# A change to a kernel

A Trainium2 kernel in raw Bass. Each change is traced through the code before it is run; then its result is given, and at the end why.

## The inputs

From the reference program:

~~~python
D_MODEL = 1024
BATCH = 1
SEQ = 256
DEPTH = 2
CHUNK = 64
HG_HEADS = 4
HG_DK = 128
HG_W = HG_HEADS * HG_DK
RET_HEADS = 4
RET_DK = 128
RET_DV = 256
RET_QK = RET_HEADS * RET_DK
RET_V = RET_HEADS * RET_DV
ML_HEADS = 4
ML_DK = 128
ML_DV = 256
ML_QK = ML_HEADS * ML_DK
ML_V = ML_HEADS * ML_DV
CONV_W = 4
D_FF = 4 * D_MODEL
EPS = 1e-6
GATE_CAP = 15.0
ROPE_BASE = 10000.0
N_EVEN = (DEPTH + 1) // 2
N_ODD = DEPTH // 2
EVEN_IN = 4 * HG_W + 2 * RET_QK + 2 * RET_V
EVEN_OUT = HG_W + RET_V
ODD_IN = 2 * ML_QK + 2 * ML_V + 2 * ML_HEADS
DEPTH_2 = 1
N_HEADS_ATTN = 8
HEAD_DIM = 64
ATTN_WIDTH = N_HEADS_ATTN * HEAD_DIM
MOBA_BLOCK = 256
MOBA_TOPK = 3
Q_CHUNK = 32
ROPE_THETA = 500000.0
ROT_DIM = HEAD_DIM // 4
CONV_WIDTH = 512
CONV_K = 3
N_BRANCH = 2
IN_COLS = 3 * ATTN_WIDTH + 3 * CONV_WIDTH + N_BRANCH * D_MODEL
N_GROUPS = 4
EXPERTS_PER_GROUP = 8
N_EXPERTS = N_GROUPS * EXPERTS_PER_GROUP
TOPK_IN_GROUP = 2
D_EXPERT = 512
MOE_BLOCK = 128
N_MOD = 6
def setup_inputs(seed=0):
    out = dict(first_inputs(seed))
    for name, value in second_inputs(seed + 1).items():
        if name != "x":
            out[name + "_2"] = value
    return out
def setup_inputs(seed=0):
    import zlib
    import numpy as np
    out = dict(_drawn_inputs(seed))
    spreads = {}
    factors = {'hg_lower_bound': 2.865,
     'od_conv_b': 6.742,
     'b_ada_2': 5.265,
     'g_norm1_2': 8.0,
     'g_norm2_2': 35.877,
     'g_q_2': 64.0,
     'g_k_2': 64.0,
     'conv_b_2': 64.0,
     'b_rg_2': 64.0,
     'b_re_2': 64.0,
     'w_pa_2': 3.709}
    for name, (base, spread) in spreads.items():
        noise = np.random.default_rng([zlib.crc32(name.encode()), seed]).standard_normal(out[name].shape)
        drawn = base * np.exp(spread * noise) if base else spread * noise
        out[name] = __import__('jax').numpy.asarray(drawn.astype(out[name].dtype))
    for name, factor in factors.items():
        out[name] = (out[name] * factor).astype(out[name].dtype)
    return out
~~~

## The kernel

This version passes the check below. Parts that the changes do not touch are left out, as marked.

~~~python
from contextlib import ExitStack
import numpy as np
import concourse.bass as bass
from concourse import mybir
F32 = mybir.dt.float32
ALU = mybir.AluOpType
ACT = mybir.ActivationFunctionType
AX = mybir.AxisListType
P = 128
T = 256
TT = T // P
D = 1024
KT = D // P
FF = 4096
EPS = 1e-6
NB = 512
CH = 64
HG_H, HG_D = 4, 128
RV_H, RV_D = 4, 256
QK = 128
AH, AD = 8, 64
NE, NG, EG, DE = 32, 4, 8, 512
GCAP = 15.0
# ... lines 24 to 46 stand in the diff
C_NEG = C_CAU + P
# ... lines 48 to 50 left out
C_ONE = C_FIRST + 8
C_PLACE = C_ONE + P
C_KEEP = C_PLACE + 64
M_LEV = 0
M_DEC = M_LEV + 8 * P
M_CS = M_DEC + 4 * 3 * P
M_END = M_CS + 4 * 64
R_G = 0
R_CW = 32
R_CB = 64
R_G1, R_G2 = 72, 80
R_CW2 = 88
R_CB2 = 100
R_C = 104
# ... lines 65 to 67 left out
Y_BLOCKS = [B_EV_OUT + EV_OUT - 1, B_MLP0 + MLP_B - 1, B_OD_OUT + OD_OUT - 1, B_MLP1 + MLP_B - 1]
NGRP = FF // NB
# ... lines 70 to 77 stand in the diff
def shape_constants():
    i = np.arange(P)
    s, t = i[:, None], i[None, :]
    keep = np.zeros((P, C_KEEP), np.float32)
# ... lines 82 to 90 left out
    half = 8
    inv = (500000.0 ** (-np.arange(0, 2 * half, 2, dtype=np.float32) / np.float32(2 * half))).astype(np.float32)
    ang = (pos[:, None] * inv[None, :]).astype(np.float32)
    for tt in range(TT):
# ... lines 95 to 107 left out
        at = M_DEC + h * 3 * P
# ... lines 109 to 114 left out
    for tt in range(TT):
# ... lines 116 to 118 left out
def block_program(nc, A, out, dump=None):
    ctx = ExitStack()
    with ctx:
        sems = {}
        def sem(name):
            if name not in sems:
                sems[name] = ctx.enter_context(nc.semaphore(name))
            return sems[name]
# ... lines 127 to 130 left out
        X = sb("x_rows", P, TT, D)
        XN = sb("xn_rows", P, TT, D)
        HT = sb("h_cols", P, KT, T)
        PR = sb("proj_rows", P, TT, 10 * NB)
        W = sb("weights", P, SLOTS, BW)
        AR = sb("arena", P, 14592)
        GA = sb("ga_rows", P, 2, D)
        CK = sb("constants", P, C_KEEP)
        GC = sb("g_cols", P, R_END)
        BC = sb("b_ada_cols", P, 48)
        MC = sb("mod_cols", P, 4, KT)
        GM = sb("gain_cols", P, 2, KT)
        ST = sb("stats", P, 256)
# ... lines 144 to 148 left out
        PS = ctx.enter_context(nc.psum_tensor("PS", [P, 8, NB], F32))
        GB = PR[:, 0, 0:D]
        def ar(at, *shape):
            n = int(np.prod(shape))
            v = AR[:, at:at + n]
            if len(shape) == 1:
                return v
            names = "abcd"[:len(shape)]
            return v.rearrange(f"p ({' '.join(names)}) -> p {' '.join(names)}",
                               **{c: k for c, k in zip(names[:-1], shape[:-1])})
        K1 = 1024
# ... lines 160 to 173 left out
        HB = ar(4 * K1, 2 * K1)
# ... lines 175 to 185 left out
        BGT = ar(9 * K1 + 16, 4, T)
        YBT = ar(10 * K1 + 16, 4, T)
        YAT = ar(11 * K1 + 16, 4, T)
        YA = ar(12 * K1 + 16, 2, 512)
        MT = ar(0, 8, T)
# ... lines 191 to 196 stand in the diff
        H2R = ar(0, TT, D)
        XG = ar(2 * K1, KT, P)
# ... lines 199 to 208 left out
        CS = ST[:, 104:112]
        IDN = CK[:, C_ID:C_ID + P]
        ONE = CK[:, C_ONE:C_ONE + P]
        def colb(ap, n):
            return ap.unsqueeze(2).to_broadcast([P, ap.shape[1], n])
# ... lines 214 to 218 left out
        def rounds(eng):
            eng.wait_ge(sem("rounds"), 1)
            return eng.value_load(RNDS[0:1, 0:1], min_val=1, max_val=T // CAP)
        def slot_of(b):
            return b % SLOTS
        def fulls(b):
            return 16 * (b // SLOTS + 1)
        def n_type(w, at):
            return w[:, bass.ds(at, NB)].rearrange("(k p) n -> p k n", p=P)
        def k_type(w, at):
            return w[bass.ds(at, NB), :].rearrange("(k p) n -> p k n", p=P)
        def wn(s):
            return W[:, s, :].rearrange("p (k n) -> p k n", k=KT)
# ... lines 232 to 235 left out
        def _(sp):
            def load(b, src):
                s = slot_of(b)
                if b >= SLOTS:
# ... lines 240 to 249 stand in the diff
                w1, w2 = A["mlp_w1"][l], A["mlp_w2"][l]
                load(base, n_type(w1, 0))
                load(base + 1, n_type(w1, NB))
                load(base + 2, k_type(w2, 0))
                with sp.Fori(0, (NGRP - 2) // 2) as i:
                    for c in range(4):
                        b = base + 3 + c
                        s = slot_of(b)
                        sp.wait_ge(sem("block_used"), i * 4 + (b - SLOTS + 1))
                        g = 1 + c // 2
# ... lines 260 to 271 stand in the diff
            for b in range(IN2):
                load(B_IN2 + b, n_type(A["w_in_2"][0], b * NB))
            load(B_PA, k_type(A["w_pa_2"][0], 0))
            load(B_PB, k_type(A["w_pb_2"][0], 0))
            for b in range(WO):
                load(B_WO + b, k_type(A["w_o_2"][0], b * NB))
            w1f = A["w1_2"][0].rearrange("e d f -> (e d) f")
# ... lines 279 to 290 stand in the diff
                        else:
# ... lines 292 to 297 stand in the diff
                  .then_inc(sem("out_stored"), 16)
            sp.wait_ge(sem("out_stored"), 32)
            if dump is not None:
                sp.dma_start(dump, X[:, :, :]).then_inc(sem("out_stored"), 16)
                sp.wait_ge(sem("out_stored"), 48)
# ... lines 303 to 320 stand in the diff
                if n >= 2:
# ... lines 322 to 344 stand in the diff
            def quad(bank, srcs):
# ... lines 346 to 348 left out
            def transpose_stream(n):
                for q in range(4):
                    tt, half = q // 2, q % 2
                    if half == 0:
                        pe.wait_ge(sem("xn_ready"), 2 * n + tt + 1)
# ... lines 354 to 397 stand in the diff
            nc.tensor.transpose(PS[:, 1, 0:48], AR[0:48, P:2 * P], IDN[0:48, 0:48])\
# ... lines 399 to 407 stand in the diff
            last.then_inc(sem("hg_qT_raw"), 1)
            proj_block(B_EV_IN + 2)
# ... lines 410 to 449 left out
            for tt in range(TT):
                for h in range(4):
# ... lines 452 to 454 left out
                    if tt:
# ... lines 456 to 462 stand in the diff
# ... lines 463 to 486 left out
            def mixed_T(srcs, evac_name, ready, base, first_bank_wait=None):
                for q, (tt, col, wv) in enumerate(srcs):
# ... lines 489 to 491 left out
                    quad(4 + q % 4, [PR[:, tt, col + j * P:col + (j + 1) * P] for j in range(4)])\
# ... lines 493 to 501 stand in the diff
            pe.wait_ge(sem("mix_T"), 6)
            for i in range(EV_OUT):
                last = out_block(B_EV_OUT + i, YT, 4 * i, i == 0, i == EV_OUT - 1)
            def mlp(l, base, norm):
                transpose_stream(norm)
                pe.wait_ge(sem("hT_ready"), 4 * norm + 4)
                def up(s, full, h):
                    pe.wait_ge(sem(f"slot{s}_full"), full)
# ... lines 510 to 516 left out
                    last.then_inc(sem("block_used"), 1)
# ... lines 518 to 529 stand in the diff
                up(slot_of(base + 1), fulls(base + 1), 1)
                down(slot_of(base + 2), fulls(base + 2), 0, H0 + 2, True, False)
                with pe.Fori(0, (NGRP - 2) // 2) as i:
                    for g in (1, 2):
                        b = base + 1 + 2 * g
                        up(slot_of(b), i * 16 + fulls(b), (g + 1) % 2)
# ... lines 536 to 546 stand in the diff
                    last = mm(PS[0:4, 7, g * T:(g + 1) * T], WG[:, k, 4 * g:4 * g + 4], HT[:, k, :],
# ... lines 548 to 552 left out
            pe.wait_ge(sem("proj_taken"), EV_IN + 2)
# ... lines 554 to 566 left out
            for h in range(4):
# ... lines 568 to 585 stand in the diff
            mixed_T([(0, 2048, 1), (1, 2048, 1), (0, 2560, 1), (1, 2560, 1)], "mix_T", "od_y", 6)
            pe.wait_ge(sem("mix_T"), 10)
            for i in range(OD_OUT):
# ... lines 589 to 598 stand in the diff
# ... lines 599 to 637 left out
            for tt in range(TT):
# ... lines 639 to 647 stand in the diff
# ... lines 648 to 653 left out
            pe.wait_ge(sem("hT_ready"), 24)
# ... lines 655 to 702 left out
                    last.then_inc(sem("block_used"), 2)
# ... lines 704 to 732 left out
                last.then_inc(sem("block_used"), 2)
            with pe.Fori(0, n_rounds) as r:
                pe.wait_ge(sem("ex_places"), r * PAIRS + 1)
# ... lines 736 to 740 left out
                pe.wait_ge(sem("ex_y0"), r * PAIRS + PAIRS)
                pe.wait_ge(sem("ex_y1"), r * PAIRS + PAIRS)
                pe.wait_ge(sem("ex_swT"), r * PAIRS + PAIRS)
# ... lines 744 to 750 stand in the diff
            chain = [0]
            def link(ins):
                chain[0] += 1
                ins.then_inc(sem("act_step"), 1)
                act.wait_ge(sem("act_step"), chain[0])
            n_proj = [0]
            def evac(cols, func, scale=1.0):
                n = n_proj[0]
                act.wait_ge(sem("block_used"), PROJ_BLOCKS[n] + 1)
                src = PS[:, 2 * (n % 2):2 * (n % 2) + 2, :]
                a(PR[:, :, cols:cols + NB], src, func, scale=scale).then_inc(sem("proj_taken"), 1)
                n_proj[0] += 1
# ... lines 763 to 784 stand in the diff
            ld("head_in", HN[:, 128:384], A["ev_ret_norm_g"][0].partition_broadcast(P))
# ... lines 786 to 793 left out
            ld("router_in", WR[:, :, NG:NG + NE], A["w_re_2"][0].rearrange("(k p) n -> p k n", p=P))
# ... lines 795 to 800 stand in the diff
            a(CS, GC[:, R_C:R_C + 8], ACT.Silu).then_inc(sem("c_silu"), 1)
# ... lines 802 to 845 left out
            def relus(l, base, i, g):
                h = g % 2
                for j in range(2):
                    if j == 0:
                        act.wait_ge(sem("hid_raw"), i * 2 + (NGRP * l + g + 1))
                    else:
                        act.wait_ge(sem("block_used"), i * 4 + (base + max(1, 2 * g)))
# ... lines 853 to 860 left out
# ... lines 861 to 871 stand in the diff
# ... lines 872 to 923 left out
            for h in range(AH):
                a(AS[:, h, 0:P], AS[:, h, 0:P], ACT.Exp, bias=ST[:, 32 + h:33 + h], scale=AD ** -0.5,
                  accum_out=ST[:, 48 + h:49 + h]).then_inc(sem("at_exp"), 1)
                a(AS[:, h, P:3 * P], AS[:, h, P:3 * P], ACT.Exp, bias=ST[:, 40 + h:41 + h], scale=AD ** -0.5,
                  accum_out=ST[:, 56 + h:57 + h]).then_inc(sem("at_exp"), 1)
# ... lines 929 to 938 left out
            for q in range(4):
                tt, half = q // 2, q % 2
# ... lines 941 to 946 stand in the diff
# ... lines 947 to 951 left out
            n_rounds = rounds(act)
# ... lines 953 to 956 left out
                act.wait_ge(sem("block_used"), n * 6 + (B_MOE + 2))
# ... lines 958 to 970 left out
        def _(dve):
            v = nc.vector
            chain = [0]
            def link(ins):
                chain[0] += 1
                ins.then_inc(sem("dve_step"), 1)
                dve.wait_ge(sem("dve_step"), chain[0])
            def tell(ins, name, value):
# ... lines 979 to 998 stand in the diff
                    tt, half = q // 2, q % 2
                    dve.wait_ge(sem("xT_ready"), 4 * n + q + 1)
# ... lines 1001 to 1027 stand in the diff
                for tt in range(TT):
# ... lines 1029 to 1035 stand in the diff
            link(v.tensor_tensor(BO, BO, LB[:, 2, :], ALU.max))
# ... lines 1037 to 1043 left out
            dve.wait_ge(sem("proj_taken"), 2)
# ... lines 1045 to 1104 left out
            dve.wait_ge(sem("proj_taken"), 6)
# ... lines 1106 to 1124 left out
            dve.wait_ge(sem("proj_taken"), 4)
# ... lines 1126 to 1128 left out
            dve.sem_inc(sem("hg_y"), 1)
            for h in range(4):
# ... lines 1131 to 1150 stand in the diff
            head_norm(PS[:, 0:4, :].rearrange("p b (h d) -> p (b h) d", h=2),
# ... lines 1152 to 1155 left out
            def hidden(l, i, g):
                h = g % 2
                for j in range(2):
# ... lines 1159 to 1172 stand in the diff
            tell(v.memset(CRv[:, :, 0:3], 0.0), "pad", 1)
# ... lines 1174 to 1198 left out
            dve.sem_inc(sem("wexp_in"), 1)
            dve.wait_ge(sem("wexp"), 1)
# ... lines 1201 to 1214 stand in the diff
            link(v.reciprocal(ST[:, 128:136], ST[:, 128:136]))
# ... lines 1216 to 1218 left out
            dve.sem_inc(sem("ml_taken"), 1)
            dve.wait_ge(sem("ml_sq"), 1)
            gate = [PR[:, tt, 2048:3072].rearrange("p (h d) -> p h d", h=4) for tt in range(TT)]
            dve.wait_ge(sem("proj_taken"), EV_IN + OD_IN)
# ... lines 1223 to 1225 left out
            residual(2)
# ... lines 1227 to 1239 stand in the diff
                for i in range(2):
# ... lines 1241 to 1254 left out
            dve.wait_ge(sem("proj_taken"), E0 + 6)
# ... lines 1256 to 1282 left out
            dve.wait_ge(sem("block_used"), B_PA + 1)
            ga, gb = PR[:, :, 3072:4096], PR[:, :, 4096:5120]
            dve.wait_ge(sem("proj_taken"), E0 + 10)
# ... lines 1286 to 1288 left out
            dve.wait_ge(sem("block_used"), B_PB + 1)
            for tt in range(TT):
                y = PS[:, 4 + 2 * tt:6 + 2 * tt, :].rearrange("p a b -> p (a b)")
# ... lines 1292 to 1306 stand in the diff
            link(v.tensor_tensor(L, PS[:, 4, 0:128].rearrange("p (t n) -> p t n", t=2)[:, :, 0:NG + NE],
                                 midb(RB[:, :], TT), ALU.add))
            dve.sem_inc(sem("router_taken"), 1)
# ... lines 1310 to 1361 left out
            dve.sem_inc(sem("rounds"), 1)
# ... lines 1363 to 1375 left out
            def pair(n, i, last_pair):
                dve.wait_ge(sem("ex_silu"), n + 1)
                dve.wait_ge(sem("block_used"), n * 6 + (B_MOE + 4))
# ... lines 1379 to 1387 left out
                dve.wait_ge(sem("block_used"), n * 6 + (B_MOE + 6))
                v.tensor_copy(YSB[:, NB:D], PS[:, 7, :]).then_inc(sem("ex_y1"), 1)
            with dve.Fori(0, n_rounds) as r:
# ... lines 1391 to 1393 left out
                with dve.Fori(0, PAIRS - 1) as i:
                    pair(r * PAIRS + i, i, False)
# ... lines 1396 to 1402 stand in the diff
       "w_pb_2", "w_o_2", "w_rg_2", "b_rg_2", "w_re_2", "b_re_2", "w1_2", "w3_2", "w2_2"]
def kernel(**inputs):
# ... lines 1405 to 1407 left out
    keep, mix = shape_constants()
    arrays, A = {}, {}
# ... lines 1410 to 1418 left out
~~~

## The check

Each version is built for the chip and then run in the instruction-level simulator with its race detector on. The run must end, and the outputs must be finite and agree with the reference within bounds. A version can fail by a data race, a semaphore race, a deadlock, NaN or inf, wrong values, a read of memory that it has not written, or a refusal by the build. The simulator fills memory that was never written with NaN and refuses most reads of bytes that still belong to an earlier tile.

## Change 1, to the kernel above

~~~diff
--- before.py
+++ after.py
@@ -24,23 +24,22 @@
 SLOTS = 4
 BW = 4096
 BIG = 1.0e30
-EV_IN, ADA_A, EV_OUT = 10, 6, 3
+EV_IN, EV_OUT = 10, 3
 MLP_B = 2 * (FF // NB)
-OD_IN, ADA_B, OD_OUT = 6, 6, 2
+OD_IN, OD_OUT = 6, 2
 IN2, PA, PB, WO = 10, 1, 1, 2
 B_EV_IN = 0
-B_ADA_A = B_EV_IN + EV_IN
-B_EV_OUT = B_ADA_A + ADA_A
+B_EV_OUT = B_EV_IN + EV_IN
 B_MLP0 = B_EV_OUT + EV_OUT
 B_OD_IN = B_MLP0 + MLP_B
-B_ADA_B = B_OD_IN + OD_IN
-B_OD_OUT = B_ADA_B + ADA_B
+B_OD_OUT = B_OD_IN + OD_IN
 B_MLP1 = B_OD_OUT + OD_OUT
 B_IN2 = B_MLP1 + MLP_B
 B_PA = B_IN2 + IN2
 B_PB = B_PA + PA
 B_WO = B_PB + PB
 B_MOE = B_WO + WO
+ADA = 6
 C_ID = 0
 C_TRI = C_ID + P
 C_CAU = C_TRI + P
@@ -70,8 +69,6 @@
 CAP = 64
 PAIRS = NE // 2
 SLOT_MOE = (4, 5, 3, 0, 1, 2)
-def ada_block(j):
-    return B_ADA_A + j if j < ADA_A else B_ADA_B + j - ADA_A
 def moe_fulls(c):
     s = SLOT_MOE[c]
     return len([b for b in range(B_MOE) if b % SLOTS == s]) if s < SLOTS else 0
@@ -191,6 +188,8 @@
         H1 = [ar(i * K1, 4, T) for i in range(2)]
         HR = [ar(2 * K1 + 512 * i, 2, T) for i in range(4)]
         PRF = PR[:, :, :].rearrange("p a b -> p (a b)")
+        AW = [PRF[:, 2 * K1 + x * BW:2 * K1 + (x + 1) * BW].rearrange("p (k n) -> p k n", k=KT) for x in range(2)]
+        AC = ar(4 * K1, ADA, NB)
         CWC = ar(8 * K1, TT, NE)
         SEL = ar(8 * K1 + 64, TT, NE)
         RK = ar(8 * K1 + 128, TT, NE)
@@ -240,10 +239,28 @@
                     sp.wait_ge(sem("block_used"), b - SLOTS + 1)
                 sp.dma_start(W[:, s, :].rearrange("p (k n) -> p k n", n=src.shape[2]), src)\
                   .then_inc(sem(f"slot{s}_full"), 16)
+            xv = A["x"][0].rearrange("(t p) n -> p t n", p=P)
+            for tt in range(TT):
+                sp.dma_start(X[:, tt, :], xv[:, tt, :]).then_inc(sem(f"x{tt}_in"), 16)
+            sp.dma_start(CK[:, :], A["keep"]).then_inc(sem("const_in"), 16)
+            def row_load(dst, src):
+                sp.dma_start(dst, src).then_inc(sem("rows_in"), 16)
+            for at, src in (
+                (R_G, A["norm_g"][0, 0:3:2, :].rearrange("i (k p) -> i k p", p=P)),
+                (R_G + 16, A["norm_g"][1, 0:3:2, :].rearrange("i (k p) -> i k p", p=P)),
+            ):
+                for i in range(2):
+                    row_load(AR[at + 8 * i:at + 8 * i + 8, 0:P], src[i])
+            row_load(AR[R_CW:R_CW + 32, 0:P], A["od_conv_w"][0].rearrange("j (k p) -> (j k) p", p=P))
+            row_load(AR[R_CB:R_CB + 8, 0:P], A["od_conv_b"].rearrange("a (k p) -> (a k) p", p=P))
+            row_load(AR[R_G1:R_G1 + 8, 0:P], A["g_norm1_2"].rearrange("a (k p) -> (a k) p", p=P))
+            row_load(AR[R_G2:R_G2 + 8, 0:P], A["g_norm2_2"].rearrange("a (k p) -> (a k) p", p=P))
+            row_load(AR[R_CW2:R_CW2 + 12, 0:P], A["conv_w_2"][0].rearrange("j (k p) -> (j k) p", p=P))
+            row_load(AR[R_CB2:R_CB2 + 4, 0:P], A["conv_b_2"].rearrange("a (k p) -> (a k) p", p=P))
+            row_load(AR[R_C:R_C + 8, 0:P], A["c_2"].rearrange("a (k p) -> (a k) p", p=P))
+            row_load(AR[0:48, P:2 * P], A["b_ada_2"].rearrange("a (k p) -> (a k) p", p=P))
             for b in range(EV_IN):
                 load(B_EV_IN + b, n_type(A["ev_w_in"][0], b * NB))
-            for b in range(ADA_A):
-                load(B_ADA_A + b, n_type(A["w_ada_2"][0], b * NB))
             for b in range(EV_OUT):
                 load(B_EV_OUT + b, k_type(A["ev_w_out"][0], b * NB))
             def mlp_loads(l, base):
@@ -260,12 +277,14 @@
                         src = n_type(w1, i * (2 * NB) + (g + 1) * NB) if c % 2 == 0 else k_type(w2, i * (2 * NB) + g * NB)
                         sp.dma_start(W[:, s, :].rearrange("p (k n) -> p k n", n=src.shape[2]), src)\
                           .then_inc(sem(f"slot{s}_full"), 16)
+                    for x in range(2):
+                        sp.wait_ge(sem("ada_free"), i * 2 + (ADA * l + x + 1))
+                        sp.dma_start(AW[x], n_type(A["w_ada_2"][0], i * (2 * NB) + (ADA * l + x) * NB))\
+                          .then_inc(sem(f"ada{x}_full"), 16)
                 load(base + MLP_B - 1, k_type(w2, (NGRP - 1) * NB))
             mlp_loads(0, B_MLP0)
             for b in range(OD_IN):
                 load(B_OD_IN + b, n_type(A["od_w_in"][0], b * NB))
-            for b in range(ADA_B):
-                load(B_ADA_B + b, n_type(A["w_ada_2"][0], (ADA_A + b) * NB))
             for b in range(OD_OUT):
                 load(B_OD_OUT + b, k_type(A["od_w_out"][0], b * NB))
             mlp_loads(1, B_MLP1)
@@ -279,12 +298,11 @@
             w3f = A["w3_2"][0].rearrange("e d f -> (e d) f")
             w2f = A["w2_2"][0].rearrange("e d f -> (e d) f")
             sp.wait_ge(sem("mg_T"), 4)
-            n_rounds = rounds(sp)
-            with sp.Fori(0, n_rounds) as r:
+            def round_loads(before):
                 with sp.Fori(0, PAIRS) as i:
                     for c in range(6):
                         kind, x = c // 2, c % 2
-                        sp.wait_ge(sem("block_used"), r * (6 * PAIRS) + i * 6 + (B_MOE + c - 5))
+                        sp.wait_ge(sem("block_used"), before + i * 6 + (B_MOE + c - 5))
                         if kind < 2:
                             w = (w1f, w3f)[kind]
                             src = w[bass.ds(i * (2 * D) + x * D, D), :].rearrange("(k p) n -> p k n", p=P)
@@ -292,6 +310,11 @@
                             src = w2f[bass.ds(i * (2 * DE) + x * DE, DE), :].rearrange("(k p) n -> p k n", p=P)
                         sp.dma_start(moe_slot(c).rearrange("p (k n) -> p k n", n=src.shape[2]), src)\
                           .then_inc(sem(f"slot{SLOT_MOE[c]}_full"), 16)
+            round_loads(0)
+            n_rounds = rounds(sp)
+            with sp.If(n_rounds > 1):
+                with sp.Fori(1, n_rounds) as r:
+                    round_loads(r * (6 * PAIRS))
             for tt in range(TT):
                 sp.wait_ge(sem("x_final"), tt + 1)
                 sp.dma_start(out[0].rearrange("(t p) n -> p t n", p=P)[:, tt, :], X[:, tt, :])\
@@ -303,18 +326,27 @@
         @block.gpsimd
         def _(pool):
             powers = [0]
-            def power(a, b):
+            def power(a, b, n, name, count):
                 powers[0] += 1
+                pool.wait_ge(sem(name), count)
+                nc.gpsimd.tensor_scalar(ST[:, a:b], ST[:, a:b], 1.0 / n, EPS, ALU.mult, ALU.add)\
+                    .then_inc(sem("mean_ready"), 1)
                 pool.wait_ge(sem("mean_ready"), powers[0])
                 nc.gpsimd.tensor_tensor(ST[:, a:b], ST[:, a:b], ST[:, 192:192 + b - a], ALU.pow)\
                     .then_inc(sem("rstd_ready"), 1)
+            def norm_powers(n):
+                for tt in range(TT):
+                    power(tt, tt + 1, D, "x_sq", 2 * n + tt + 1)
+            def y_powers(r):
+                for tt in range(TT):
+                    power(2 + tt, 3 + tt, D, "y_sq", 2 * r + tt + 1)
             def gains(r, name, count):
                 pool.wait_ge(sem(name), count)
                 nc.gpsimd.dma_start(GB, A["norm_g"][r // 2, 1 + 2 * (r % 2)].partition_broadcast(P))\
                     .then_inc(sem("gain_in"), 16)
             nc.gpsimd.memset(ST[:, 192:224], -0.5).then_inc(sem("half_ready"), 1)
             pool.wait_ge(sem("half_ready"), 1)
-            power(0, 2)
+            norm_powers(0)
             pool.wait_ge(sem("hg_kT"), 2)
             for n in range(8):
                 pool.wait_ge(sem("hg_exp"), n + 1)
@@ -322,23 +354,23 @@
                     pool.wait_ge(sem("hg_prod"), n)
                 nc.gpsimd.tensor_tensor(KS[n % 2], KTT, EX[n % 2].rearrange("p (a b) -> p a b", a=4),
                                         ALU.mult).then_inc(sem("hg_ks"), 1)
-            power(16, 24)
-            power(16, 24)
+            power(16, 24, HG_D, "sums_ready", 1)
+            power(16, 24, RV_D, "sums_ready", 2)
             gains(0, "mix_T", 6)
-            power(2, 4)
+            y_powers(0)
+            norm_powers(1)
             gains(1, "res_done", 1)
-            power(0, 2)
-            power(2, 4)
-            power(0, 2)
-            power(16, 24)
+            y_powers(1)
+            norm_powers(2)
+            power(16, 24, RV_D, "sums_ready", 3)
             gains(2, "mix_T", 10)
-            power(2, 4)
+            y_powers(2)
+            norm_powers(3)
             gains(3, "res_done", 3)
-            power(0, 2)
-            power(2, 4)
-            power(0, 2)
-            power(128, 160)
-            power(0, 2)
+            y_powers(3)
+            norm_powers(4)
+            power(128, 160, AD, "sums_ready", 4)
+            norm_powers(5)
         @block.tensor
         def _(pe):
             mm = nc.tensor.matmul
@@ -354,44 +386,40 @@
                     quad(4 + q, [XN[:, tt, (4 * half + j) * P:(4 * half + j + 1) * P] for j in range(4)])\
                         .then_inc(sem("xT_ready"), 1)
             proj_n = [0]
-            def proj_block(b):
+            def proj_block(b, norm=None):
                 s, n = slot_of(b), proj_n[0]
                 pe.wait_ge(sem(f"slot{s}_full"), fulls(b))
                 if n >= 2:
                     pe.wait_ge(sem("proj_taken"), n - 1)
                 for tt in range(TT):
+                    if norm is not None:
+                        pe.wait_ge(sem("hT_ready"), 4 * norm + 2 * tt + 2)
                     for k in range(KT):
                         last = mm(PS[:, 2 * (n % 2) + tt, :], HT[:, k, tt * P:(tt + 1) * P], wn(s)[:, k, :],
                                   start=(k == 0), stop=(k == KT - 1))
                 last.then_inc(sem("block_used"), 1)
                 proj_n[0] += 1
-            def ada(j):
-                b = ada_block(j)
-                s, bank = slot_of(b), 2 * (j % 2)
-                pe.wait_ge(sem(f"slot{s}_full"), fulls(b))
-                if j >= 2:
-                    pe.wait_ge(sem("ada_taken"), j - 1)
-                if j // 2 in (2, 5):
-                    for k in range(KT):
-                        last = mm(PS[:, bank, :], CS[:, k:k + 1].to_broadcast([P, P]), wn(s)[:, k, :],
-                                  start=(k == 0), stop=(k == KT - 1))
-                else:
+            def modulation(l):
+                pe.wait_ge(sem("ada_sum"), ADA * (l + 1))
+                for j in range(4):
                     for n in range(4):
-                        for k in range(KT):
-                            last = mm(PS[:, bank, n:n + 1], wn(s)[:, k, n * P:(n + 1) * P], CS[:, k:k + 1],
-                                      start=(k == 0), stop=(k == KT - 1))
-                last.then_inc(sem("block_used"), 1)
-            def out_block(b, lhs, k0, first, last_k, bank=0):
+                        mm(PS[:, 4, 4 * j + n:4 * j + n + 1], AC[:, j, n * P:(n + 1) * P], ONE[:, 0:1],
+                           start=True, stop=True)
+                for j in range(2):
+                    last = mm(PS[:, 6 + j, :], ONE, AC[:, 4 + j, :], start=True, stop=True)
+                last.then_inc(sem("mod_raw"), 1)
+            def out_block(b, lhs, k0, first, last_k, bank=0, mark=True):
                 s = slot_of(b)
                 pe.wait_ge(sem(f"slot{s}_full"), fulls(b))
-                for kk in range(4):
-                    for tt in range(TT):
+                for tt in range(TT):
+                    for kk in range(4):
                         for n in range(2):
                             last = mm(PS[:, bank + 2 * tt + n, :], lhs[:, k0 + kk, tt * P:(tt + 1) * P],
                                       wk(s)[:, kk, n * NB:(n + 1) * NB],
                                       start=(first and kk == 0), stop=(last_k and kk == 3))
+                    if last_k and mark and tt == 0:
+                        last.then_inc(sem("y_tile0"), 1)
                 last.then_inc(sem("block_used"), 1)
-                return last
             pe.wait_ge(sem("rows_in"), 16 * 12)
             pe.wait_ge(sem("const_in"), 16)
             nc.tensor.transpose(PS[:, 0, 0:R_END], AR[0:R_END, 0:P], IDN[0:R_END, 0:R_END])
@@ -399,9 +427,8 @@
                 .then_inc(sem("cols_ready"), 1)
             transpose_stream(0)
             pe.wait_ge(sem("cols_taken"), 1)
-            pe.wait_ge(sem("hT_ready"), 4)
             for b in range(2):
-                proj_block(B_EV_IN + b)
+                proj_block(B_EV_IN + b, 0 if b == 0 else None)
             pe.wait_ge(sem("proj_taken"), 1)
             for tt in range(TT):
                 last = quad(4 + tt, [PR[:, tt, h * P:(h + 1) * P] for h in range(4)])
@@ -456,7 +483,6 @@
                         last = mm(o, S01[:, h, :], PR[:, 0, 2 * NB + h * P:2 * NB + (h + 1) * P],
                                   start=False, stop=True)
             last.then_inc(sem("hg_out"), 1)
-            pe.wait_ge(sem("c_silu"), 1)
             def retention():
                 pe.wait_ge(sem("rope_done"), 1)
                 pe.wait_ge(sem("hg_y"), 1)
@@ -493,9 +519,6 @@
                         .then_inc(sem(evac_name + "_raw"), 1)
             retention()
             pe.wait_ge(sem("proj_taken"), EV_IN)
-            for j in range(ADA_A):
-                ada(j)
-            pe.wait_ge(sem("ada_taken"), ADA_A)
             values(3072, "ret_p", "ret_out")
             mixed_T([(0, 1536, 1), (1, 1536, 1), (0, 4096, 2), (1, 4096, 2), (0, 4608, 2), (1, 4608, 2)],
                     "mix_T", "ev_y", 0)
@@ -518,12 +541,14 @@
                 def down(s, full, h, hid, start, stop):
                     pe.wait_ge(sem(f"slot{s}_full"), full)
                     pe.wait_ge(sem("hid_ready"), hid)
-                    for kk in range(4):
-                        for tt in range(TT):
+                    for tt in range(TT):
+                        for kk in range(4):
                             for n in range(2):
                                 last = mm(PS[:, 2 * tt + n, :], H1[h][:, kk, tt * P:(tt + 1) * P],
                                           wk(s)[:, kk, n * NB:(n + 1) * NB],
                                           start=(start and kk == 0), stop=(stop and kk == 3))
+                        if stop and tt == 0:
+                            last.then_inc(sem("y_tile0"), 1)
                     last.then_inc(sem("block_used"), 1)
                 H0 = l * 2 * NGRP
                 up(slot_of(base), fulls(base), 0)
@@ -536,11 +561,11 @@
                         down(slot_of(b + 1), i * 16 + fulls(b + 1), g % 2, i * 4 + (H0 + 2 * g + 2), False, False)
                 b = base + MLP_B - 1
                 down(slot_of(b), fulls(b), (NGRP - 1) % 2, H0 + 2 * NGRP, False, True)
+                modulation(l)
             mlp(0, B_MLP0, 1)
             transpose_stream(2)
-            pe.wait_ge(sem("hT_ready"), 12)
             for b in range(2):
-                proj_block(B_OD_IN + b)
+                proj_block(B_OD_IN + b, 2 if b == 0 else None)
             pe.wait_ge(sem("gate_in"), 48)
             for g in range(2):
                 for k in range(KT):
@@ -568,18 +593,13 @@
                 last = mm(PS[:, 5 + h // 2, (h % 2) * T:(h % 2 + 1) * T], CK[0:4, C_SEL + h * P:C_SEL + (h + 1) * P],
                           GR[:, 4, :], start=True, stop=True)
             last.then_inc(sem("mrow_raw"), 1)
-            pe.wait_ge(sem("proj_taken"), EV_IN + OD_IN)
-            for j in range(ADA_A, ADA_A + ADA_B // 2):
-                ada(j)
             pe.wait_ge(sem("conv_done"), 1)
             pe.wait_ge(sem("wexp_in"), 1)
             for h in range(4):
                 mm(PS[:, 4 + h, 0:T], CT[:, 4 + h, 0:P], CT[:, h, 0:T], start=True, stop=True)
                 mm(PS[:, 4 + h, T:T + P], CT[:, 4 + h, P:T], CT[:, h, P:T], start=True, stop=True)\
                     .then_inc(sem("ml_s"), 1)
-            for j in range(ADA_A + ADA_B // 2, ADA_A + ADA_B):
-                ada(j)
-            pe.wait_ge(sem("ada_taken"), ADA_A + ADA_B)
+            pe.wait_ge(sem("proj_taken"), EV_IN + OD_IN)
             pe.wait_ge(sem("ml_p"), 4)
             values(1024, "ml_p", "ml_out", dens=PS[:, 4, 0:8])
             pe.wait_ge(sem("ml_taken"), 1)
@@ -589,10 +609,9 @@
                 out_block(B_OD_OUT + i, YT, 4 * i, i == 0, i == OD_OUT - 1)
             mlp(1, B_MLP1, 3)
             transpose_stream(4)
-            pe.wait_ge(sem("hT_ready"), 20)
             E0 = EV_IN + OD_IN
             for b in range(6):
-                proj_block(B_IN2 + b)
+                proj_block(B_IN2 + b, 4 if b == 0 else None)
             pe.wait_ge(sem("qk_ready"), 1)
             for q in range(4):
                 tt, half = q // 2, q % 2
@@ -639,9 +658,9 @@
                 quad(4 + tt, [YA[:, tt, j * P:(j + 1) * P] for j in range(4)]).then_inc(sem("ya_T_raw"), 1)
             pe.wait_ge(sem("ya_T"), 2)
             pe.wait_ge(sem("proj_taken"), E0 + IN2)
-            out_block(B_PA, YAT, 0, True, True)
+            out_block(B_PA, YAT, 0, True, True, mark=False)
             pe.wait_ge(sem("yb_ready"), 1)
-            out_block(B_PB, YBT, 0, True, True, bank=4)
+            out_block(B_PB, YBT, 0, True, True, bank=4, mark=False)
             pe.wait_ge(sem("merged"), 1)
             for q in range(4):
                 tt, half = q // 2, q % 2
@@ -744,7 +763,8 @@
                 scatter()
             for bank in range(4):
                 last = mm(PS[:, bank, :], ZERO[:, 0:P], ZERO, start=False, stop=True, skip_group_check=True)
-            last.then_inc(sem("moe_rows"), 1)
+                if bank % 2:
+                    last.then_inc(sem("moe_rows"), 1)
         @block.scalar
         def _(act):
             a = nc.scalar.activation
@@ -763,22 +783,6 @@
                 act.wait_ge(sem("proj_taken"), n + 1)
             def ld(name, dst, src):
                 nc.scalar.dma_start(dst, src).then_inc(sem(name), 16)
-            ld("x_in", X[:, :, :], A["x"][0].rearrange("(t p) n -> p t n", p=P))
-            ld("const_in", CK[:, :], A["keep"])
-            for at, src in (
-                (R_G, A["norm_g"][0, 0:3:2, :].rearrange("i (k p) -> i k p", p=P)),
-                (R_G + 16, A["norm_g"][1, 0:3:2, :].rearrange("i (k p) -> i k p", p=P)),
-            ):
-                for i in range(2):
-                    ld("rows_in", AR[at + 8 * i:at + 8 * i + 8, 0:P], src[i])
-            ld("rows_in", AR[R_CW:R_CW + 32, 0:P], A["od_conv_w"][0].rearrange("j (k p) -> (j k) p", p=P))
-            ld("rows_in", AR[R_CB:R_CB + 8, 0:P], A["od_conv_b"].rearrange("a (k p) -> (a k) p", p=P))
-            ld("rows_in", AR[R_G1:R_G1 + 8, 0:P], A["g_norm1_2"].rearrange("a (k p) -> (a k) p", p=P))
-            ld("rows_in", AR[R_G2:R_G2 + 8, 0:P], A["g_norm2_2"].rearrange("a (k p) -> (a k) p", p=P))
-            ld("rows_in", AR[R_CW2:R_CW2 + 12, 0:P], A["conv_w_2"][0].rearrange("j (k p) -> (j k) p", p=P))
-            ld("rows_in", AR[R_CB2:R_CB2 + 4, 0:P], A["conv_b_2"].rearrange("a (k p) -> (a k) p", p=P))
-            ld("rows_in", AR[R_C:R_C + 8, 0:P], A["c_2"].rearrange("a (k p) -> (a k) p", p=P))
-            ld("rows_in", AR[0:48, P:2 * P], A["b_ada_2"].rearrange("a (k p) -> (a k) p", p=P))
             ld("lb_in", LB, A["hg_lower_bound"].partition_broadcast(P))
             ld("mix_in", MX, A["mix"])
             ld("head_in", HN[:, 0:128], A["ev_hg_norm_g"][0].partition_broadcast(P))
@@ -795,6 +799,14 @@
             ld("gate_in", WG[:, :, :], A["od_w_in"][0, :, 6 * NB:6 * NB + 8].rearrange("(k p) n -> p k n", p=P))
             for g in range(2):
                 ld("gate_in", G4[:, g:g + 1], A["od_gate_b"][0, g].rearrange("(h a) -> h a", a=1))
+            def stream_squares(n):
+                for tt in range(TT):
+                    if n == 0:
+                        act.wait_ge(sem(f"x{tt}_in"), 16)
+                    else:
+                        act.wait_ge(sem("x_new"), 2 * (n - 1) + tt + 1)
+                    a(XN[:, tt, :], X[:, tt, :], ACT.Square, accum_out=ST[:, tt:tt + 1]).then_inc(sem("x_sq"), 1)
+            stream_squares(0)
             act.wait_ge(sem("cols_ready"), 1)
             link(a(GC[:, :], PS[:, 0, 0:R_END], ACT.Copy))
             a(BC[:, :], PS[:, 1, 0:48], ACT.Copy).then_inc(sem("cols_taken"), 1)
@@ -861,11 +873,15 @@
             n_y = [0]
             def y_square():
                 n = n_y[0]
-                act.wait_ge(sem("block_used"), Y_BLOCKS[n] + 1)
-                for tt in range(TT):
+                for tt in range(TT):
+                    if tt == 0:
+                        act.wait_ge(sem("y_tile0"), n + 1)
+                    else:
+                        act.wait_ge(sem("block_used"), Y_BLOCKS[n] + 1)
                     a(XN[:, tt, :].rearrange("p (a b) -> p a b", a=2), PS[:, 2 * tt:2 * tt + 2, :], ACT.Square,
                       accum_out=ST[:, 2 + tt:3 + tt]).then_inc(sem("y_sq"), 1)
                 n_y[0] += 1
+                stream_squares(n_y[0])
             y_square()
             mlp(0, B_MLP0)
             y_square()
@@ -941,6 +957,7 @@
                 act.wait_ge(sem("mg_T_raw"), q + 1)
                 a(MT[:, 4 * half:4 * half + 4, tt * P:(tt + 1) * P],
                   PS[:, 4 + q, :].rearrange("p (h t) -> p h t", h=4), ACT.Copy).then_inc(sem("mg_T"), 1)
+            stream_squares(5)
             for q in range(4):
                 tt, half = q // 2, q % 2
                 act.wait_ge(sem("h2_raw"), q + 1)
@@ -979,20 +996,16 @@
                 ins.then_inc(sem(name), 1)
                 dve.wait_ge(sem(name), value)
             rstd_n = [0]
-            def rstd(dst, src, n):
+            def rstd():
                 rstd_n[0] += 1
-                v.tensor_scalar(dst, src, 1.0 / n, EPS, ALU.mult, ALU.add).then_inc(sem("mean_ready"), 1)
                 dve.wait_ge(sem("rstd_ready"), rstd_n[0])
             norm_n = [0]
             def norm(gain, shift=None):
                 n = norm_n[0]
                 for tt in range(TT):
-                    link(v.tensor_tensor_reduce(XN[:, tt, :], X[:, tt, :], X[:, tt, :], 1.0, 0.0,
-                                                ALU.mult, ALU.add, ST[:, tt:tt + 1]))
-                rstd(ST[:, 0:2], ST[:, 0:2], D)
-                for tt in range(TT):
-                    tell(v.tensor_scalar(XN[:, tt, :], X[:, tt, :], ST[:, tt:tt + 1], None, ALU.mult),
-                         "xn_ready", 2 * n + tt + 1)
+                    rstd()
+                    v.tensor_scalar(XN[:, tt, :], X[:, tt, :], ST[:, tt:tt + 1], None, ALU.mult)\
+                        .then_inc(sem("xn_ready"), 1)
                 if n == 0:
                     dve.wait_ge(sem("cols_taken"), 1)
                 for q in range(4):
@@ -1001,27 +1014,34 @@
                     dst = HT[:, 4 * half:4 * half + 4, tt * P:(tt + 1) * P]
                     src = PS[:, 4 + q, :].rearrange("p (k t) -> p k t", k=4)
                     if shift is None:
-                        tell(v.tensor_tensor(dst, src, colb(gain[:, 4 * half:4 * half + 4], P), ALU.mult),
-                             "hT_ready", 4 * n + q + 1)
+                        v.tensor_tensor(dst, src, colb(gain[:, 4 * half:4 * half + 4], P), ALU.mult)\
+                            .then_inc(sem("hT_ready"), 1)
                     else:
                         link(v.tensor_tensor(dst, src, colb(gain[:, 4 * half:4 * half + 4], P), ALU.mult))
-                        tell(v.tensor_tensor(dst, dst, colb(shift[:, 4 * half:4 * half + 4], P), ALU.add),
-                             "hT_ready", 4 * n + q + 1)
+                        v.tensor_tensor(dst, dst, colb(shift[:, 4 * half:4 * half + 4], P), ALU.add)\
+                            .then_inc(sem("hT_ready"), 1)
                 norm_n[0] += 1
             def residual(r):
-                dve.wait_ge(sem("y_sq"), 2 * r + 2)
                 dve.wait_ge(sem("gain_in"), 16 * (r + 1))
-                rstd(ST[:, 2:4], ST[:, 2:4], D)
-                for tt in range(TT):
+                for tt in range(TT):
+                    rstd()
                     y = PS[:, 2 * tt:2 * tt + 2, :]
                     xn = XN[:, tt, :].rearrange("p (a b) -> p a b", a=2)
                     link(v.scalar_tensor_tensor(xn, y, ST[:, 2 + tt:3 + tt],
                                                 GB.rearrange("p (a b) -> p a b", a=2), ALU.mult, ALU.mult))
-                    link(v.tensor_tensor(X[:, tt, :], X[:, tt, :], XN[:, tt, :], ALU.add))
+                    tell(v.tensor_tensor(X[:, tt, :], X[:, tt, :], XN[:, tt, :], ALU.add), "x_new", 2 * r + tt + 1)
                 dve.sem_inc(sem("res_done"), 1)
+            def modulation(l):
+                dve.wait_ge(sem("mod_raw"), l + 1)
+                link(v.tensor_tensor(MC[:, 2 * l:2 * l + 2, :].rearrange("p a b -> p (a b)"), PS[:, 4, 0:16],
+                                     BC[:, 24 * l:24 * l + 16], ALU.add))
+                if l == 0:
+                    dve.wait_ge(sem("ga_in"), 32)
+                ga = GA[:, l, :].rearrange("p (a b) -> p a b", a=2)
+                link(v.tensor_tensor(ga, ga, PS[:, 6:8, :], ALU.add))
             def head_norm(src, sq, groups, width, g, gate, tmp, name, value):
-                link(v.tensor_reduce(ST[:, 16:16 + groups], sq, AX.X, ALU.add))
-                rstd(ST[:, 16:16 + groups], ST[:, 16:16 + groups], width)
+                v.tensor_reduce(ST[:, 16:16 + groups], sq, AX.X, ALU.add).then_inc(sem("sums_ready"), 1)
+                rstd()
                 link(v.tensor_tensor(tmp, src, colb(ST[:, 16:16 + groups], width), ALU.mult))
                 link(v.tensor_tensor(tmp, tmp, midb(g, groups), ALU.mult))
                 half = groups // 2
@@ -1029,7 +1049,7 @@
                     tell(v.tensor_tensor(gate[tt], gate[tt], tmp[:, tt * half:(tt + 1) * half, :], ALU.mult),
                          name + "_half", 2 * (value - 1) + tt + 1)
                 dve.sem_inc(sem(name), 1)
-            dve.wait_ge(sem("x_in"), 16)
+            dve.sem_inc(sem("ada_free"), 2)
             norm(GC[:, R_G:R_G + 8])
             dve.wait_ge(sem("lb_in"), 16)
             link(v.tensor_tensor(BO, LB[:, 0, :], LB[:, 1, :], ALU.max))
@@ -1131,20 +1151,6 @@
                 dve.wait_ge(sem("ret_s"), h + 1)
                 tell(v.tensor_tensor(PT[:, h, :], PS[:, 4 + h, 0:3 * P],
                                      MX[:, M_DEC + h * 3 * P:M_DEC + (h + 1) * 3 * P], ALU.mult), "ret_p", h + 1)
-            def ada_take(j):
-                kind, half = j // 2, j % 2
-                dve.wait_ge(sem("block_used"), ada_block(j) + 1)
-                if kind in (2, 5):
-                    dve.wait_ge(sem("ga_in"), 32)
-                    g = GA[:, kind // 3, half * NB:(half + 1) * NB]
-                    tell(v.tensor_tensor(g, g, PS[:, 2 * (j % 2), :], ALU.add), "ada_taken", j + 1)
-                else:
-                    c = (0, 1, None, 2, 3)[kind]
-                    tell(v.tensor_tensor(MC[:, c, 4 * half:4 * half + 4], PS[:, 2 * (j % 2), 0:4],
-                                         BC[:, 8 * kind + 4 * half:8 * kind + 4 * half + 4], ALU.add),
-                         "ada_taken", j + 1)
-            for j in range(ADA_A):
-                ada_take(j)
             dve.wait_ge(sem("ret_sq"), 1)
             gate = [PR[:, tt, 4096:5120].rearrange("p (h d) -> p h d", h=4) for tt in range(TT)]
             dve.wait_ge(sem("proj_taken"), 10)
@@ -1159,14 +1165,29 @@
                     dve.wait_ge(sem("hid_relu"), i * 4 + (2 * NGRP * l + 2 * g + j + 1))
                     v.tensor_tensor(H1[h][:, 2 * j:2 * j + 2, :], HR[2 * h + j], HR[2 * h + j], ALU.mult)\
                         .then_inc(sem("hid_ready"), 1)
+            def ada_sums(l, i, x):
+                j = i * 2 + (ADA * l + x)
+                dve.wait_ge(sem(f"ada{x}_full"), i * 16 + 16 * (ADA // 2 * l + 1))
+                acc = AC[:, bass.ds(i * 2 + x, 1), :].rearrange("p a b -> p (a b)")
+                v.tensor_scalar(acc, AW[x][:, 0, :], CS[:, 0:1], None, ALU.mult).then_inc(sem("ada_step"), 1)
+                for k in range(1, KT):
+                    dve.wait_ge(sem("ada_step"), j * (KT - 1) + k)
+                    v.scalar_tensor_tensor(acc, AW[x][:, k, :], CS[:, k:k + 1], acc, ALU.mult, ALU.add)\
+                        .then_inc(sem("ada_step" if k < KT - 1 else "ada_sum"), 1)
+                dve.wait_ge(sem("ada_sum"), j + 1)
+                dve.sem_inc(sem("ada_free"), 1)
             def mlp(l):
+                if l == 0:
+                    dve.wait_ge(sem("c_silu"), 1)
                 for g in (0, 1):
                     hidden(l, 0, g)
                 with dve.Fori(0, (NGRP - 2) // 2) as i:
                     for g in (2, 3):
                         hidden(l, i, g)
+                        ada_sums(l, i, g - 2)
             mlp(0)
             residual(1)
+            modulation(0)
             norm(GC[:, R_G + 16:R_G + 24])
             dve.wait_ge(sem("gate_in"), 48)
             tell(v.tensor_scalar(G4[:, 2:4], G4[:, 0:2], 1.0 / GCAP, None, ALU.mult), "gate_b", 1)
@@ -1201,14 +1222,10 @@
             for at in (0, T):
                 link(v.tensor_tensor(HBW[:, :, at:at + P], HBW[:, :, at:at + P],
                                      midb(CK[:, C_CAU:C_CAU + P], 4), ALU.mult))
-            for j in range(ADA_A, ADA_A + ADA_B // 2):
-                ada_take(j)
             for h in range(4):
                 dve.wait_ge(sem("ml_s"), h + 1)
                 tell(v.scalar_tensor_tensor(PT[:, h, :], PS[:, 4 + h, 0:3 * P], QK ** -0.5, HBW[:, h, :],
                                             ALU.mult, ALU.mult), "ml_p", h + 1)
-            for j in range(ADA_A + ADA_B // 2, ADA_A + ADA_B):
-                ada_take(j)
             dve.wait_ge(sem("ml_out"), 1)
             link(v.scalar_tensor_tensor(ST[:, 128:136], PS[:, 4, 0:8], -1.0, ST[:, 120:128], ALU.mult, ALU.max))
             link(v.tensor_tensor(ST[:, 128:136], PS[:, 4, 0:8], ST[:, 128:136], ALU.max))
@@ -1227,13 +1244,15 @@
             norm(GC[:, R_G + 24:R_G + 32])
             mlp(1)
             residual(3)
+            modulation(1)
             for i in range(2):
                 link(v.scalar_tensor_tensor(GM[:, i, :], MC[:, 2 * i + 1, :], 1.0,
                                             GC[:, (R_G1, R_G2)[i]:(R_G1, R_G2)[i] + 8], ALU.add, ALU.mult))
             norm(GM[:, 0, :], MC[:, 0, :])
             dve.wait_ge(sem("qk_sq"), 1)
-            link(v.tensor_reduce(ST[:, 128:160], HB.rearrange("p (g d) -> p g d", d=AD), AX.X, ALU.add))
-            rstd(ST[:, 128:160], ST[:, 128:160], AD)
+            v.tensor_reduce(ST[:, 128:160], HB.rearrange("p (g d) -> p g d", d=AD), AX.X, ALU.add)\
+                .then_inc(sem("sums_ready"), 1)
+            rstd()
             for tt in range(TT):
                 qk = PR[:, tt, 0:1024].rearrange("p (g d) -> p g d", d=AD)
                 link(v.tensor_tensor(qk, qk, colb(ST[:, 128 + 16 * tt:144 + 16 * tt], AD), ALU.mult))
@@ -1292,15 +1311,14 @@
                 link(v.tensor_tensor(gb[:, tt, :], gb[:, tt, :], y, ALU.mult))
                 link(v.tensor_tensor(ga[:, tt, :], ga[:, tt, :], gb[:, tt, :], ALU.add))
             dve.sem_inc(sem("merged"), 1)
-            def gated_residual(i, name, value):
-                dve.wait_ge(sem(name), value)
-                for tt in range(TT):
+            def gated_residual(i, waits):
+                for tt in range(TT):
+                    dve.wait_ge(sem(waits[tt][0]), waits[tt][1])
                     y = PS[:, 2 * tt:2 * tt + 2, :].rearrange("p a b -> p (a b)")
                     link(v.tensor_tensor(XN[:, tt, :], y, GA[:, i, :], ALU.mult))
-                    link(v.tensor_tensor(X[:, tt, :], X[:, tt, :], XN[:, tt, :], ALU.add))
-                    if i:
-                        dve.sem_inc(sem("x_final"), 1)
-            gated_residual(0, "block_used", B_WO + WO)
+                    tell(v.tensor_tensor(X[:, tt, :], X[:, tt, :], XN[:, tt, :], ALU.add),
+                         ("x_new", "x_final")[i], (9, 1)[i] + tt)
+            gated_residual(0, (("y_tile0", 5), ("block_used", B_WO + WO)))
             norm(GM[:, 1, :], MC[:, 2, :])
             dve.wait_ge(sem("router_raw"), 1)
             L = ar(8 * K1 + 512, TT, NG + NE)
@@ -1396,7 +1414,7 @@
                 pair(r * PAIRS + (PAIRS - 1), PAIRS - 1, True)
                 v.tensor_scalar(RK, RK, -float(CAP), None, ALU.add).then_inc(sem("next_places"), 1)
                 dve.wait_ge(sem("next_places"), r + 1)
-            gated_residual(1, "moe_rows", 1)
+            gated_residual(1, (("moe_rows", 1), ("moe_rows", 2)))
 _IN = ["x", "norm_g", "hg_lower_bound", "ev_w_in", "ev_hg_norm_g", "ev_ret_norm_g", "ev_w_out", "od_w_in",
        "od_conv_w", "od_conv_b", "od_gate_b", "od_ml_norm_g", "od_w_out", "mlp_w1", "mlp_w2", "c_2", "w_ada_2",
        "b_ada_2", "g_norm1_2", "g_norm2_2", "w_in_2", "g_q_2", "g_k_2", "conv_w_2", "conv_b_2", "w_pa_2",
~~~

### Trace

1. Hunks in order.
- Constants: the ada blocks leave the numbering, so B_EV_OUT=10, B_MLP0=13, B_OD_IN=29, B_OD_OUT=35, B_MLP1=37, B_IN2=53, B_PA=63, B_PB=64, B_WO=65, B_MOE=67 (was 79).
- Buffers: AW[0:2] are views of PR; AC is arena 4096..7168.
- SP: x, keep and row loads move in; ada loads go into the MLP loop (`ada_free`, `ada{x}_full`); MoE round 0 loads before `rounds`.
- Pool: `power` also does the mean step, on x_sq, y_sq or sums_ready.
- PE: partial hT waits, `modulation`, tt-outer output loops, `y_tile0`, two `moe_rows` increments.
- ACT: `stream_squares`, and a split y_square.
- DVE: squares and means removed, `ada_sums` and `modulation` added, per-tile residuals, `x_new`.

2. Is the slot arithmetic still right? Blocks stay in order and b%4 gives the slot. B_MOE%4 is 3 as before, so SLOT_MOE c=2 is slot 3. Its last block is 63, and `B_MOE + c - 5` = 64 asks for blocks 0..63. For c=3, slot 0 held block 64 and the wait is 65. c=4 and c=5 give 66 and 67 for blocks 65 and 66. These counts fit.

3. Start loads. rows_in receives 4+8=12 DMAs, and PE waits 16*12. `x_in` is gone; ACT waits `x{tt}_in`. DVE's first X read follows `rstd_ready`, which follows Pool's `x_sq` wait, which follows ACT. The chain carries the DMA order to DVE.

4. Pool order against DVE's rstd calls. DVE: norm 0 (2), head norms (1+1), residual 0 (2), norm 1 (2), residual 1, norm 2, ml head (1), residual 2, norm 3, residual 3, norm 4, qk (1), norm 5. Pool lists the same order, with sums_ready 1, 2, 3, 4 and widths 128, 256, 256, 64. `tensor_scalar` then `pow` on the same ST columns has a `mean_ready` wait between, and that semaphore now has only Pool incrementing it.

5. Can ACT, blocked in `stream_squares(1)`, block what it waits for? It waits x_new 1 and 2. Residual 0 needs y_powers(0), from y_sq already issued, and gain_in 16 from `gains(0,"mix_T",6)`, earlier in Pool. Pool then reaches norm_powers(1), waiting x_sq 3 and 4. `gains(1,"res_done",1)` follows and residual 0 supplies it. No cycle. The fifth call waits 9 and 10; gated_residual(0) tells 9+tt. It sits after ACT's mg_T copies and before h2_raw, and that residual needs only PE.

6. XN hazards. y_square tt=0 writes XN[:,0]; DVE overwrites it after rstd; ACT squares X into it only after `x_new`, whose add read XN. DVE then scales into it after the next rstd. Tile 1 is disjoint. The squares that `stream_squares` and `y_square` write into XN are read by nobody. PE's earlier transposes of XN completed before hT_ready and the later matmuls.

7. PSUM of the split output. With tt outside, banks 0 and 1 finish before `y_tile0`, while PE continues in 2 and 3. Matmuls complete in program order by the Trainium skill's TensorE page, so the marked matmul covers its predecessors. ACT reading 0:2 beside PE in 2:4 is a different-bank access. Marks: EV_OUT 1, MLP0 2, OD_OUT 3, MLP1 4, WO 5; PA and PB pass mark=False. The WO call is in left-out lines; its count of 5 needs the default mark. Only the last block of each group has last_k. `return last` is dropped; the EV assignment stores None and nothing printed uses it.

8. Ada loads. AW covers flat 2048..10239 of PR's 10240, and GB is 0..1023, so gain DMAs stay clear. Is PR still read at the first load? SP's preceding c=3 wait is block_used >= base+3, past `down` of group 0, hence after mixed_T and the residual. For l=1 ada_free is already 8, so it does not guard PR for j=6, but the base+3 wait again does. The next PR writers, the projection evacuations, follow hT_ready, which DVE issues after the sums.

9. ada_free by hand: starts at 2. j=0 wants 1, j=1 wants 2, j=2 wants 3 (sum 0 done), j=5 wants 6 (sums 0..3), j=11 wants 12. Each reuse is covered. ada0_full: i=0, l=0 wants 16; i=2 wants 48; l=1, i=0 wants 64, the fourth load. The next load into AW[x] waits for its consumer, so no two loads share a count.

10. ada_step: seven increments per j (k=0..6); wait j*7+k for k=1..7. At j=0, k=7 wants 7, met by k=6's increment; j=5 begins at 35. The last op goes to ada_sum, waited j+1. The accumulation is ordered.

11. Could SP and DVE stall each other? SP in iteration i=1 needs block_used base+7, which needs hidden g=2 of DVE trip 0, ahead of sum 0. Sum 0 needs AW[0] from SP trip 0, gated only by base+3. DVE then does hidden g=3, whose blocks are already loaded. No loop closes.

12. `modulation`: PE writes banks 4, 6 and 7 after `down` waited all hid_ready, so relus have left them. DVE reads them before its norm; transpose_stream(2) overwrites them only after xn_ready. Sixteen single-shot columns each have start=True; clearing bits leaves data. Values: j=0..3 fill MC 2l and 2l+1 with BC 24l..24l+15, and AC 4 and 5 go to GA[l], matching the old kinds. ONE's fill is in left-out lines, but its name and broadcast use fit. AC's arena range avoids H1 (0..2047) and HR (2048..4095). Whether a persistent table sits at 4096..7167 is not printed; HB already claims 4096..6143. CS at ST 104:112 is clear of printed writers.

13. Removed ada waits. proj_taken EV_IN stays before `values`; EV_IN+OD_IN moves before the ml `values`, the reader of v and writer of banks 0..3. Score banks 4..7 still have conv_done and wexp_in.

14. Partial hT: 4*norm+2*tt+2 is both halves of tile tt. DVE meanwhile writes the other tile's columns.

15. MoE prefetch. Slots 4 and 5 fill after mg_T 4, before routing ends. The last printed PR reads are the merge and its transposes, both before mg_T. The slots' exact bytes are left out. `If(n_rounds > 1)` with Fori(1, n_rounds) gives r*96, matching the former offset. Round 0's loads need PE only, and PE reads rounds itself. RNDS' bytes are left out.

16. moe_rows rises after banks 1 and 3; the tiles wait 1 and 2.

17. Weighing: no printed line produces a fault. The riskiest access is the ada DMA into PR, closed by `sp.wait_ge(sem("block_used"), i * 4 + (b - SLOTS + 1))` at c=3. What remains is hidden layout, for AC and for the MoE slots. The forecast is a pass.

Verdict before the run: it passes the check (chance of passing: 80 in 100).

### Result

The version passed the check.

## Why change 1 passed

A near version failed with a data race:

~~~text
PsumBankConflict: PSUM bank conflict (core 0): PE WRITE(PS) and the earlier DVE READ(PS) both use PSUM bank 0, partitions 0-31, and nothing orders them: the earlier instruction is DVE instruction #384 and engine PE is only synchronized with DVE instructions through #383.
Prior Instruction I-3936 : DVE TensorTensor wait:S[y_tile0]>=5 out=[dt.float32@xn_rows_set:[[2048, 128], [1, 1024]]] in=[dt.float32@PS_set:[[4096, 128], [1, 1024]], dt.float32@ga_rows_set:[[2048, 128], [1, 1024]]] op=AluOpType.mult  update:S[dve_step]++1
[cut]
~~~

From that version to this one (the hunks that bear on the fault; 2 others are left out):

~~~diff
--- before.py
+++ after.py
@@ -393,5 +409,5 @@
                     last = mm(PS[:, 6 + j, :], ONE, AC[:, 4 + j, :], start=True, stop=True)
                 last.then_inc(sem("mod_raw"), 1)
-            def out_block(b, lhs, k0, first, last_k, bank=0):
+            def out_block(b, lhs, k0, first, last_k, bank=0, mark=True):
                 s = slot_of(b)
                 pe.wait_ge(sem(f"slot{s}_full"), fulls(b))
@@ -402,5 +418,5 @@
                                       wk(s)[:, kk, n * NB:(n + 1) * NB],
                                       start=(first and kk == 0), stop=(last_k and kk == 3))
-                    if last_k and tt == 0:
+                    if last_k and mark and tt == 0:
                         last.then_inc(sem("y_tile0"), 1)
                 last.then_inc(sem("block_used"), 1)
@@ -643,7 +659,7 @@
             pe.wait_ge(sem("ya_T"), 2)
             pe.wait_ge(sem("proj_taken"), E0 + IN2)
-            out_block(B_PA, YAT, 0, True, True)
+            out_block(B_PA, YAT, 0, True, True, mark=False)
             pe.wait_ge(sem("yb_ready"), 1)
-            out_block(B_PB, YBT, 0, True, True, bank=4)
+            out_block(B_PB, YBT, 0, True, True, bank=4, mark=False)
             pe.wait_ge(sem("merged"), 1)
             for q in range(4):
~~~

The easiest place to break is the count behind `gated_residual(0, (("y_tile0", 5), ("block_used", B_WO + WO)))`. `y_tile0` only counts marks. EV_OUT, MLP0, OD_OUT and MLP1 give 1 to 4, and DVE needs the fifth mark to be w_o's.

PA and PB also call `out_block` with `last_k` True. What keeps the count right is `if last_k and mark and tt == 0:` together with `mark=False` on both calls.

The near version lacked `mark`, so PA gave 5, PB 6 and w_o 7. Its message shows the DVE TensorTensor with `wait:S[y_tile0]>=5` reading PS and `ga_rows`, against a PE write of bank 0 that nothing orders. DVE had already passed `block_used` at `B_PB + 1`, so the write is likely w_o's; the message does not name that instruction.

Before the change, the read waited for `"block_used", B_WO + WO`, which no earlier block can satisfy.

The deciding rule, that a wait must not be one that earlier increments can satisfy before its own producer is done, comes from the code and the message. The Trainium skill's PSUM page adds that two engines in one bank and quadrant at once raise an error and are not arbitrated. The passing version has tile 0's banks finished before mark 5, while PE goes on in banks 2 and 3.

On a chip. No chip run of this version is shown, and a pass in the simulator leaves that open.

The trace in hindsight. The forecast was right. Step 7 decided it: it counts the marks 1 to 5 and notes "PA and PB pass mark=False". Step 17 ranks the ada DMA into PR as riskiest, though the near version's run exposes the count in step 7.

Step 5 is false in "The fifth call waits 9 and 10": that is `stream_squares(5)`, the sixth call, since they run from 0 to 5. The waits 9 and 10 are right.

Steps 7 (the w_o call), 12 (the fill of ONE, tables near AC) and 15 (bytes of the MoE slots and RNDS) rested on left-out lines. The pass settles those doubts for the simulator only.

To carry over. When a helper gains a semaphore increment under a flag such as `last_k`, list every call that meets the flag, in program order, and recount each wait; calls whose output no waiter takes through that semaphore must either not add to it or be counted in those waits.
